# A change to a kernel

A Trainium2 kernel in raw Bass. Each change is traced through the code before it is run; then its result is given, and at the end why.

## The inputs

From the reference program:

~~~python
D_MODEL = 1024
BATCH = 1
SEQ = 256
DEPTH = 1
CHUNK = 64
RNN_WIDTH = 1024
RNN_BLOCKS = 16
RNN_BLOCK_DIM = RNN_WIDTH // RNN_BLOCKS
CONV_WIDTH = 4
LRU_C = 8.0
FOX_HEADS = 16
FOX_HEAD_DIM = 64
FOX_WIDTH = FOX_HEADS * FOX_HEAD_DIM
QUERY_BLOCK = 128
N_BRANCHES = 2
IN_COLS = 2 * RNN_WIDTH + 3 * FOX_WIDTH + FOX_HEADS + N_BRANCHES * D_MODEL
N_EXPERTS = 32
TOP_K = 4
D_FF = 1024
SWIGLU_LIMIT = 7.0
SWIGLU_ALPHA = 1.702
RMS_EPS = 1e-6
kernel_name = "hybrid_rglru_fox_moe_block"
_drawn_inputs = setup_inputs
def setup_inputs(seed: int = 0) -> dict:
    key = jax.random.key(seed)
    ks = jax.random.split(key, 24)
    f32 = jnp.float32
    nrm = lambda k, shape, scale: jax.random.normal(k, shape, f32) * scale
    u = jax.random.uniform(ks[9], (RNN_WIDTH,), f32, 0.9, 0.999)
    sig_l = u ** (1.0 / LRU_C)
    lru_lambda = jnp.log(sig_l) - jnp.log1p(-sig_l)
    return {
        "x": nrm(ks[0], (BATCH, SEQ, D_MODEL), 1.0),
        "g_mix": 1.0 + nrm(ks[1], (D_MODEL,), 0.02),
        "w_in": nrm(ks[2], (D_MODEL, IN_COLS), D_MODEL ** -0.5),
        "conv_w": nrm(ks[3], (CONV_WIDTH, RNN_WIDTH), CONV_WIDTH ** -0.5),
        "conv_b": nrm(ks[4], (RNN_WIDTH,), 0.01),
        "w_rg": nrm(ks[5], (RNN_BLOCKS, RNN_BLOCK_DIM, RNN_BLOCK_DIM), RNN_BLOCK_DIM ** -0.5),
        "b_rg": nrm(ks[6], (RNN_WIDTH,), 0.01),
        "w_ig": nrm(ks[7], (RNN_BLOCKS, RNN_BLOCK_DIM, RNN_BLOCK_DIM), RNN_BLOCK_DIM ** -0.5),
        "b_ig": nrm(ks[8], (RNN_WIDTH,), 0.01),
        "lru_lambda": lru_lambda,
        "b_f": 2.0 + nrm(ks[10], (FOX_HEADS,), 0.1),
        "w_lru_out": nrm(ks[11], (RNN_WIDTH, D_MODEL), RNN_WIDTH ** -0.5),
        "w_fox_out": nrm(ks[12], (FOX_WIDTH, D_MODEL), FOX_WIDTH ** -0.5),
        "w_o": nrm(ks[13], (D_MODEL, D_MODEL), D_MODEL ** -0.5),
        "g_ffn": 1.0 + nrm(ks[14], (D_MODEL,), 0.02),
        "w_router": nrm(ks[15], (D_MODEL, N_EXPERTS), D_MODEL ** -0.5),
        "b_router": nrm(ks[16], (N_EXPERTS,), 0.01),
        "w_gate_up": nrm(ks[17], (N_EXPERTS, D_MODEL, 2 * D_FF), D_MODEL ** -0.5),
        "b_gate_up": nrm(ks[18], (N_EXPERTS, 2 * D_FF), 0.01),
        "w_down": nrm(ks[19], (N_EXPERTS, D_FF, D_MODEL), D_FF ** -0.5),
        "b_down": nrm(ks[20], (N_EXPERTS, D_MODEL), 0.01),
        "g_final": 1.0 + nrm(ks[21], (D_MODEL,), 0.02),
    }
def setup_inputs(seed=0):
    import zlib
    import numpy as np
    out = dict(_drawn_inputs(seed))
    spreads = {}
    factors = {'b_rg': 26.616, 'b_ig': 25.74, 'b_gate_up': 8.0, 'b_down': 8.0, 'g_final': 20.972}
    for name, (base, spread) in spreads.items():
        noise = np.random.default_rng([zlib.crc32(name.encode()), seed]).standard_normal(out[name].shape)
        drawn = base * np.exp(spread * noise) if base else spread * noise
        out[name] = __import__('jax').numpy.asarray(drawn.astype(out[name].dtype))
    for name, factor in factors.items():
        out[name] = (out[name] * factor).astype(out[name].dtype)
    return out
~~~

## The kernel

This version passes the check below. Parts that the changes do not touch are left out, as marked.

~~~python
import math
from contextlib import ExitStack
import numpy as np
import concourse.bass as bass
from concourse import mybir
F32 = mybir.dt.float32
F32R = mybir.dt.float32r
I32 = mybir.dt.int32
ALU = mybir.AluOpType
ACT = mybir.ActivationFunctionType
AX = mybir.AxisListType
P = 128
S, D = 256, 1024
TT = S // P
KT = D // P
HEADS, HD = 16, 64
F_REST, F_ROWS = 96, 112
N_EXP, TOP_K, FF = 32, 4, 1024
CONV = 4
RMS_EPS = 1e-6
LRU_C = 8.0
LIMIT, ALPHA = 7.0, 1.702
MASKED = -1e30
BIG = 3.0e38
CC = 256
CHUNK = 2048
MIX_RING = 8
SLOTS = 64
ROUNDS = S // SLOTS
PAIRS = N_EXP // 2
GU_CHUNKS, DN_CHUNKS = KT, KT // 2
EXP_CHUNKS = GU_CHUNKS + DN_CHUNKS
ALL_CHUNKS = N_EXP * EXP_CHUNKS
C_LRU, C_K, C_Q, C_V, C_LG, C_GL, C_GF, C_WL, C_WF, C_WO = (4 * i for i in range(10))
MIX_CHUNKS = 40
W_IN_COL = {C_LRU: 0, C_K: 3072, C_Q: 2048, C_V: 4096, C_LG: 1024, C_GL: 5136, C_GF: 6160}
F_COL = 5120
assert MIX_CHUNKS % MIX_RING == 0
def together(e0):
    return [(e, c) for lo, hi in ((0, GU_CHUNKS), (GU_CHUNKS, EXP_CHUNKS)) for e in (e0, e0 + 1) for c in range(lo, hi)]
ORDER = together(0) + [(e, c) for e in range(2, N_EXP - 2) for c in range(EXP_CHUNKS)] + together(N_EXP - 2)
PLACE = {ec: q for q, ec in enumerate(ORDER)}
SCRATCH = 1024
N_PLACES = 23
PAIR_AT = [1, 3, 5, 7, 9, 21, 19, 11, 13, 15, 17]
SINGLES = 12
QUAD_AT = [7, 19, 11, 15, 1]
FIRST = [0] + [p + i for p in PAIR_AT for i in range(2)]
QUAD_FROM, QUAD_TO = EXP_CHUNKS * 8, EXP_CHUNKS * (N_EXP - 4)
def plan():
    loads = [(h, 1, FIRST[h % N_PLACES]) for h in range(N_PLACES + 1 + SINGLES)]
    for turn, h in enumerate(range(N_PLACES + 1 + SINGLES, QUAD_FROM, 2)):
        loads.append((h, 2, PAIR_AT[(turn + SINGLES // 2) % len(PAIR_AT)]))
    for turn, h in enumerate(range(QUAD_FROM, ALL_CHUNKS, 4)):
        p = QUAD_AT[turn % len(QUAD_AT)]
        loads += [(h, 4, p)] if h < QUAD_TO else [(h, 2, p), (h + 2, 2, p + 2)]
    h, _, p = loads.pop()
    return loads + [(h, 1, p), (h + 1, 1, p + 1)]
LOADS = plan()
BY_HALVES = range(N_PLACES - 4, N_PLACES)
AFTER, COUNT, LOAD_OF, PLACE_OF, TOTAL = [], [], {}, {}, [0] * N_PLACES
_last = {}
for _i, (_h, _n, _p) in enumerate(LOADS):
    AFTER.append(max((_last.get(_p + _m, -1) for _m in range(_n))))
    TOTAL[_p] += 2 if _i in BY_HALVES else 1
    COUNT.append(TOTAL[_p])
    for _m in range(_n):
        _last[_p + _m] = _h + _m
        LOAD_OF[_h + _m], PLACE_OF[_h + _m] = _i, _p + _m
EARLY = {20: 0, 24: 1, 32: 2, 36: 3}
NVEC = 72
V_GMIX, V_CONVW, V_CONVB, V_BRG, V_BIG, V_LAM, V_GFFN = 0, 8, 40, 48, 56, 64, 72
def hybrid_block(nc, x, g_mix, w_in, conv_w, conv_b, w_rg, b_rg, w_ig, b_ig, lru_lambda, b_f,
                 w_lru_out, w_fox_out, w_o, g_ffn, w_router, b_router, w_gate_up, b_gate_up,
                 w_down, b_down, g_final, out):
    ctx = ExitStack()
    with ctx:
        def sb(name, shape, dt=F32):
            return ctx.enter_context(nc.sbuf_tensor(name, shape, dt))
        def bank(name):
            return ctx.enter_context(nc.psum_tensor(name, [P, 512], F32))
        def sem(name):
            return ctx.enter_context(nc.semaphore(name))
        def alias(name, shape, dt, at):
            return nc.alloc_sbuf_tensor_at(name, shape, dt, offset=at)
        BUF = 4 * CHUNK
        PADDED = 4 * KT * (S + CONV - 1)
# ... lines 88 to 90 left out
        def take(n=BUF):
            at = where[0]
            where[0] += n
            return at
        def room(name, n):
            sb(name, [P, n // 4])
            return nc.sbuf_base - n
# ... lines 98 to 112 left out
        XC = alias("XC", [P, KT, S], F32, xc_at)
        r_at, i_at = at["r"], at["i"]
        R = alias("R", [P, KT, S], F32, r_at)
        I = alias("I", [P, KT, S], F32, i_at)
        y_hi = alias("y_hi", [P, KT, S], F32R, r_at)
        y_lo = alias("y_lo", [P, KT, S], F32R, i_at)
        LG = alias("LG", [P, KT, S], F32, lg_at)
        Q = alias("Q", [P, KT, S], F32, q_at)
        K = alias("K", [P, KT, S], F32, k_at)
        V = alias("V", [P, TT, D], F32, v_at)
        gl_at = take()
        GL = alias("GL", [P, KT, S], F32, gl_at)
        GF = alias("GF", [P, KT, S], F32, lp_at)
        probs_at = room("probs", 2 * 4 * 2 * 3 * P)
        L = alias("L", [P, 2, 3 * P], F32, probs_at)
        PT = alias("PT", [P, 2, 3 * P], F32, probs_at + 4 * 2 * 3 * P)
# ... lines 129 to 149 left out
        def flat(t):
            return t[:, :, :].rearrange("p a b -> p (a b)")
# ... lines 152 to 165 left out
        def as_read(t):
            return t.rearrange("q t (m i n) -> q t m i n", m=2, i=4)
# ... lines 168 to 170 left out
        slot = [alias(f"slot{i}", [P, CHUNK], F32, p) for i, p in enumerate(place_at)]
# ... lines 172 to 176 left out
        def strips(c):
            return as_read(x2)[:, :, c // 2, :, c % 2 * 64:c % 2 * 64 + 64]
        def h2T_at(k):
            return x_sb[:, k % 2, k // 2 * S:(k // 2 + 1) * S] if k < KT - 2 else h2T_tail[:, k % 2, :]
# ... lines 181 to 191 left out
        actT = gate.rearrange("p (j h s) -> p j h s", h=2, s=SLOTS)
        actT_late = alias("actT_late", [P, 512], F32, bias_at)[:, :].rearrange("p (j h s) -> p j h s", h=2, s=SLOTS)
        Y = flat(x_sb)[:, 1536:2048]
# ... lines 195 to 201 left out
        EW = N_EXP + TOP_K
# ... lines 203 to 211 left out
        acc_pair = [ctx.enter_context(nc.psum_tensor(n, [P, 1024], F32)) for n in ("s", "pt")]
        ps, (pt, po) = ([both[:, 0:512], both[:, 512:1024]] for both in acc_pair)
        ga, gb = bank("ga"), bank("gb")
# ... lines 215 to 221 left out
        loaded = [sem(f"slot{i}_loaded") for i in range(N_PLACES)]
# ... lines 223 to 229 left out
        chunk_done = sem("chunk_done")
# ... lines 231 to 247 left out
                             "pt_ready", "o_psum", "o_evac"))
        sumsq2, sumsq2_ready, rms2, bgu_part_ready, bgu_split, rest_row_ready, h2T_psum, h2T_ready, router_psum, neg_top, exp_top, mask_ready, pos_psum = (
            sem(n) for n in ("sumsq2", "sumsq2_ready", "rms2", "bgu_part_ready", "bgu_split", "rest_row_ready", "h2T_psum", "h2T_ready", "router_psum", "neg_top",
                             "exp_top", "mask_ready", "pos_psum"))
        comb_ready, maxp_ready, maxT_psum, flag_ready = (
            sem(n) for n in ("comb_ready", "maxp_ready", "maxT_psum", "flag_ready"))
        sel_first, gathered_early, first_by_act, first_by_dve = sem("sel_first"), sem("gathered_early"), sem("first_by_act"), sem("first_by_dve")
        sel_ready, selw_ready, onehot_ready, gathered, hga_ready, hgb_ready, gate_ready, up_ready, sig_ready, glu_ready, act_ready = (
            sem(n) for n in ("sel_ready", "selw_ready", "onehot_ready", "gathered", "hga_ready", "hgb_ready", "gate_ready",
                             "up_ready", "sig_ready", "glu_ready", "act_ready"))
        selw_transposed, selwt_ready, act_transposed, actT_ready, y_ready, scattered = (
            sem(n) for n in ("selw_transposed", "selwt_ready", "act_transposed", "actT_ready", "y_ready",
                             "scattered"))
        moe_round = sem("moe_round")
        bdn_split, table_sets, h2T_last, marked = sem("bdn_split"), sem("table_sets"), sem("h2T_last"), sem("marked")
        sumsq3, rms3, final_ready, out_stored = (sem(n) for n in ("sumsq3", "rms3", "final_ready", "out_stored"))
        block = ctx.enter_context(nc.Block())
        def mixer_chunk_src(c):
            g = c // 4 * 4
            if g == C_V:
                pair, half = divmod(c - g, 2)
                col = W_IN_COL[g] + pair * 2 * CC
                return w_in[half * D // 2:(half + 1) * D // 2, col:col + 2 * CC].rearrange("(k p) n -> p k n", p=P)
            if g in W_IN_COL:
                w, col = w_in, W_IN_COL[g] + (c - g) * CC
            else:
                w, col = {C_WL: w_lru_out, C_WF: w_fox_out, C_WO: w_o}[g], (c - g) * CC
            return w[:, col:col + CC].rearrange("(k p) n -> p k n", p=P)
        @block.sync
        def _(sp):
            for t in range(TT):
                sp.dma_start(x_sb[:, t, :], x[0, t * P:(t + 1) * P, :]).then_inc(x_loaded[t], 16)
            def load_src(e, c, n):
                if c < GU_CHUNKS:
                    rows, i0 = w_gate_up[bass.ds(e, 1), c // 4 * 4 * P:(c // 4 + 1) * 4 * P, :], c % 4
                else:
                    j, i0 = divmod(c - GU_CHUNKS, 2)
                    rows = w_down[bass.ds(e, 1), 4 * j * P:4 * (j + 1) * P, :]
                return rows.rearrange("e (p i) n -> p (e i n)", i=4)[:, i0 * CHUNK:(i0 + n) * CHUNK]
            def mix_split(c):
                sp.wait_ge(lo_front_ready, c + 1)
                sp.wait_ge(lo_back_ready, c + 1)
            free_after = {mix_at[i]: (lambda c=MIX_CHUNKS - MIX_RING + i: mix_split(c)) for i in range(MIX_RING)}
            free_after[at["spare"]] = free_after[at["spare2"]] = lambda: None
            free_after[lg_at] = lambda: sp.wait_ge(ylru_ready, 1)
            free_after[k_at] = lambda: sp.wait_ge(s_psum, HEADS)
            free_after[v_at] = lambda: sp.wait_ge(o_psum, HEADS)
            free_after[q_at] = lambda: (sp.wait_ge(o_hi_ready, 2), sp.wait_ge(o_lo_ready, 2))
            free_after[hl_at] = lambda: sp.wait_ge(chunk_done, C_WF + 4)
            free_after[lp_at] = lambda: sp.wait_ge(merged_ready, 5)
            free_after[xc_at] = lambda: (sp.wait_ge(m_hi_ready, 5), sp.wait_ge(m_lo_ready, 5))
            free_after[whi_at[0]] = free_after[wlo_at[0]] = lambda: sp.wait_ge(chunk_done, MIX_CHUNKS - 1)
            def load_expert(load):
                h, n, p = LOADS[load]
                e, c = ORDER[h]
                if AFTER[load] < 0:
                    free_after[place_at[p]]()
                else:
                    sp.wait_ge(chunk_done, MIX_CHUNKS + AFTER[load] + 1)
                to = {1: slot, 2: pairs, 4: quads}[n][p]
                if n < 4 or c < GU_CHUNKS:
                    sp.dma_start(to[:, :], load_src(e, c, n)).then_inc(loaded[p], 16)
                else:
                    sp.dma_start(to[:, :].rearrange("p (m x) -> p m x", m=2),
                                 w_down[bass.ds(e, 1), :, :].rearrange("e (m p i) n -> p (e m) (i n)", m=2, p=P)).then_inc(loaded[p], 16)
            for c in range(MIX_CHUNKS):
                if c == 4:
# ... lines 315 to 332 left out
                        for h in range(2):
                            sp.dma_start(bd[HD * h:HD * h + HD, :, HD * h:HD * h + HD], heads[h]).then_inc(gatew_loaded, 16)
            load_expert(len(EARLY))
            for i in range(4):
                sp.dma_start(bgu_raw[i * N_EXP:(i + 1) * N_EXP, :].rearrange("e (q n) -> e q n", q=2),
                             b_gate_up.rearrange("e (q h n) -> h e q n", q=2, h=2)[i // 2]).then_inc(late_loaded, 16)
            for i in range(4):
                sp.dma_start(bdn_raw[i * N_EXP:(i + 1) * N_EXP, :], b_down[:, i // 2 * 512:(i // 2 + 1) * 512]).then_inc(late_loaded, 16)
            for load in range(len(EARLY) + 1, BY_HALVES[0]):
                load_expert(load)
            for part in range(2):
                if part == 0:
                    sp.wait_ge(half_chunk, 3)
                else:
                    sp.wait_ge(chunk_done, MIX_CHUNKS)
                for load in BY_HALVES:
                    h, _, p = LOADS[load]
                    cols = slice(part * CHUNK // 2, (part + 1) * CHUNK // 2)
                    sp.dma_start(slot[p][:, cols], load_src(*ORDER[h], 1)[:, cols]).then_inc(loaded[p], 16)
            for load in range(N_PLACES, len(LOADS)):
                load_expert(load)
            sp.wait_ge(chunk_done, MIX_CHUNKS + N_PLACES + 1)
            sp.dma_start(gfin_b, g_final.rearrange("(a n) -> a n", a=1).broadcast_to([P, D])).then_inc(gfin_loaded, 16)
            sp.wait_ge(flag_ready, 1)
            over = sp.value_load(flag_i[0:1, 0:1], min_val=0, max_val=1)
            with sp.If(over > 0):
                sp.wait_ge(chunk_done, MIX_CHUNKS + ALL_CHUNKS)
                with sp.Fori(1, ROUNDS) as r:
                    with sp.Fori(0, N_EXP) as e:
                        for c in range(EXP_CHUNKS):
                            sp.wait_ge(chunk_done, r * ALL_CHUNKS + e * EXP_CHUNKS + (MIX_CHUNKS + c - EXP_CHUNKS + 1))
                            sp.dma_start(slot[spill + c][:, :], load_src(e, c, 1)).then_inc(loaded[spill + c], 16)
            sp.end_ifs()
            for t in range(TT):
                for h in range(2):
                    sp.wait_ge(final_ready, 2 * t + h + 1)
                    sp.dma_start(out[0, t * P:(t + 1) * P, h * 512:(h + 1) * 512],
                                 yo[:, t, h * 512:(h + 1) * 512]).then_inc(out_stored, 16)
            sp.wait_ge(out_stored, 16 * TT * 2)
        @block.gpsimd
        def _(g):
            steps = [0]
            def link(ins):
                steps[0] += 1
                ins.then_inc(gp_step, 1)
                g.wait_ge(gp_step, steps[0])
# ... lines 379 to 418 left out
        def _(act):
            steps = [0]
            def link(ins):
                steps[0] += 1
                ins.then_inc(act_step, 1)
                act.wait_ge(act_step, steps[0])
# ... lines 425 to 435 left out
            def evac(c):
                g, j = c // 4 * 4, c % 4
                act.wait_ge(chunk_done, c + 1)
                src = pj[c % 2][:, :].rearrange("p (a s) -> p a s", a=2)
                if g == C_V:
# ... lines 441 to 449 left out
            def split(c):
                act.wait_ge(mix_loaded[c % MIX_RING], 16 * (c // MIX_RING + 1))
                if c >= 2:
                    act.wait_ge(chunk_done, c - 1)
                act.activation(w_hi[c % 2][:, :, :], mix[c % MIX_RING].rearrange("p (k n) -> p k n", k=KT),
                               ACT.Identity).then_inc(hi_ready, 1)
            def after_chunk(c):
                if c + 2 < MIX_CHUNKS:
                    split(c + 2)
                if c < C_WL:
                    evac(c)
            def first_tap(c):
                act.wait_ge(pad_ready, 1)
                act.wait_ge(act_evac, c + 1)
                for j in (2 * c, 2 * c + 1):
                    act.activation(XC[:, j, :], lru_pad[:, j, 0:S], ACT.Identity, scale=vec[:, V_CONVW + j:V_CONVW + j + 1],
                                   bias=vec[:, V_CONVB + j:V_CONVB + j + 1]).then_inc(tap_ready, 1)
# ... lines 467 to 475 left out
            split(2)
            act.wait_ge(chunk_done, 1)
            act.activation(lru_pad[:, 0, CONV - 1:], pj[0][:, 0:S], ACT.Identity)
            act.activation(lru_pad[:, 1, CONV - 1:], gb[:, 0:S], ACT.Identity).then_inc(act_evac, 1)
            act.wait_ge(hT_lo_ready, 4)
            for j in range(KT):
# ... lines 482 to 547 left out
            for j in range(3):
                after_chunk(C_WF + j)
                act.wait_ge(chunk_done, C_WF + j + 1)
                act.wait_ge(merged_ready, j + 1)
                act.activation(y_hi[:, 2 * j:2 * j + 2, :], mg[:, 2 * j:2 * j + 2, :], ACT.Identity).then_inc(m_hi_ready, 1)
# ... lines 553 to 597 left out
            def hg_copy(p):
                act.wait_ge(gathered, p * 2 + 1)
                for k in range(KT // 2):
                    ins = act.activation(hg[:, k, :, :], ga[:, k * P:(k + 1) * P].rearrange("p (i s) -> p i s", i=2), ACT.Identity,
                                         scale=gain[:, k // 4, k % 4:k % 4 + 1])
                ins.then_inc(hga_ready, 1)
            def sigmoid_of(n):
                act.wait_ge(gate_ready, n + 1)
                act.activation(sig, gate, ACT.Sigmoid, scale=ALPHA).then_inc(sig_ready, 1)
            def actT_copy(n, to=actT, src=pj[0]):
                act.wait_ge(act_transposed, n + 1)
                act.activation(to, src[:, :].rearrange("p (j h s) -> p j h s", h=2, s=SLOTS), ACT.Identity).then_inc(actT_ready, 1)
            def selWT_copy(p, src=pj[1]):
                act.wait_ge(selw_transposed, p + 1)
                act.activation(selWT, src[:, :].rearrange("p (i n) -> p i n", i=2), ACT.Identity).then_inc(selwt_ready, 1)
            def Y_copy(n, chunks=None):
                act.wait_ge(chunk_done, n * EXP_CHUNKS + (MIX_CHUNKS + EXP_CHUNKS) if chunks is None else chunks)
                act.activation(Y, gb[:, :], ACT.Identity).then_inc(y_ready, 1)
            def first_copy(j, ready):
                for k in (2 * j, 2 * j + 1):
                    ins = act.activation(hg[:, k, :, :], quarter_bank[j][:, k % 2 * P:(k % 2 + 1) * P].rearrange("p (i s) -> p i s", i=2),
                                         ACT.Identity, scale=gain[:, k // 4, k % 4:k % 4 + 1])
                    ins.then_inc(ready, 1)
# ... lines 621 to 647 left out
            actT_copy(N_EXP - 1)
            act.wait_ge(chunk_done, MIX_CHUNKS + ALL_CHUNKS - DN_CHUNKS)
            act.activation(Y, gb[:, :], ACT.Identity).then_inc(y_ready, 1)
            act.wait_ge(flag_ready, 1)
            over = act.value_load(flag_i[0:1, 0:1], min_val=0, max_val=1)
# ... lines 653 to 666 left out
            act.end_ifs()
            act.activation(stat[:, 60:61], epsc[:, 0:1], ACT.Sqrt).then_inc(rms3, 1)
            act.wait_ge(gfin_loaded, 16)
            for t in range(TT):
                act.wait_ge(scattered, TT * N_EXP - 1 + t)
                act.activation(junk[t], acc_pair[t][:, :], ACT.Square, accum_out=stat[:, 62 + t:63 + t]).then_inc(sumsq3, 1)
                act.wait_ge(sumsq3, t + 1)
                act.activation(stat[:, 64 + t:65 + t], stat[:, 62 + t:63 + t], ACT.Sqrt, scale=1.0 / D,
                               bias=epsc[:, 0:1]).then_inc(rms3, 1)
        @block.vector
        def _(dve):
            v = nc.vector
            steps = [0]
            def link(ins):
                steps[0] += 1
                ins.then_inc(dve_step, 1)
                dve.wait_ge(dve_step, steps[0])
# ... lines 684 to 694 left out
            for t in range(TT):
                v.tensor_scalar(xs[:, t, :], x_sb[:, t, :], stat[:, 4 + t:5 + t], None, ALU.mult).then_inc(xs_ready, 1)
            v.memset(lru_pad[:, :, 0:CONV - 1], 0.0).then_inc(pad_ready, 1)
            dve.wait_ge(vec_psum, 1)
# ... lines 699 to 701 left out
            def split_lower(c):
                dve.wait_ge(hi_ready, c + 1)
                src = mix[c % MIX_RING].rearrange("p (k n) -> p k n", k=KT)
                for half, ready in ((slice(0, KT // 2), lo_front_ready), (slice(KT // 2, KT), lo_back_ready)):
                    v.tensor_tensor(w_lo[c % 2][:, half, :], src[:, half, :], w_hi[c % 2][:, half, :].bitcast(F32),
                                    ALU.subtract).then_inc(ready, 1)
# ... lines 708 to 733 left out
            def half_log1p_start(e, y, w, q):
                link(v.tensor_scalar(w, e, 2.0, None, ALU.add))
                link(v.reciprocal(w, w))
                link(v.tensor_tensor(y, e, w, ALU.mult))
                link(v.tensor_tensor(w, y, y, ALU.mult))
                link(v.tensor_scalar(q, w, 1.0 / 15.0, None, ALU.mult))
            def half_log1p_end(y, w, q):
                for k in (13, 11, 9, 7, 5, 3):
                    link(v.scalar_tensor_tensor(q, q, 1.0 / k, w, ALU.add, ALU.mult))
                link(v.scalar_tensor_tensor(q, q, 1.0, y, ALU.add, ALU.mult))
            def decay(j):
                dve.wait_ge(ri_ready, 2 * j + 1)
                v.tensor_scalar(R[:, j, :], R[:, j, :], lam[:, 0, j:j + 1], None, ALU.mult).then_inc(loga_ready, 1)
# ... lines 747 to 791 left out
            def merge_lru(c):
                dve.wait_ge(gl_ready, 1)
                dve.wait_ge(chunk_done, C_WL + c + 1)
                v.tensor_tensor(mg[:, 2 * c:2 * c + 2, :], pj[c % 2][:, :].rearrange("p (a s) -> p a s", a=2),
                                GL[:, 2 * c:2 * c + 2, :], ALU.mult).then_inc(dve_evac, 1)
# ... lines 797 to 882 left out
            def build_onehot(p):
                v.tensor_tensor(onehot[:, :, :], pick[:, bass.ds(p * 2, 2)].unsqueeze(2).broadcast_to([P, 2, P]),
                                same_half[:, :].unsqueeze(1).broadcast_to([P, 2, P]), ALU.mult).then_inc(onehot_ready, 1)
# ... lines 886 to 894 left out
            def add_last(t):
                v.tensor_tensor(strips(3)[:, t, :, :].rearrange("q i n -> q n i"),
                                x_sb[:, t, 3 * CC:].rearrange("q (n i) -> q n i", i=4),
                                pj[1 - t][:, t * CC:(t + 1) * CC].rearrange("q (n i) -> q n i", i=4), ALU.add).then_inc(x2_last, 1)
            def copy_h2T(t):
                dve.wait_ge(h2T_psum, 4 + 2 * t)
                cols = slice(t * P, (t + 1) * P)
                v.tensor_copy(h2T_tail[:, :, cols], acc[1][1][:, :].rearrange("p (a b) -> p a b", a=2)[:, :, cols]).then_inc(h2T_last, 1)
            def sum_squares(t):
                dve.wait_ge(sumsq2, TT * 3 + t + 1)
                v.tensor_reduce(stat[:, 20 + t:21 + t], stat[:, 48 + 4 * t:52 + 4 * t], AX.X, ALU.add).then_inc(sumsq2_ready, 1)
            def rms_inverse(t):
                dve.wait_ge(rms2, t + 1)
                link(v.reciprocal(stat[:, 26 + t:27 + t], stat[:, 22 + t:23 + t]))
            def logits(t):
                dve.wait_ge(router_psum, t + 1)
                link(v.scalar_tensor_tensor(lg[:, t, TOP_K:], (ga, gb)[t][:, 0:N_EXP], stat[:, 26 + t:27 + t],
                                            brt[:, :], ALU.mult, ALU.add))
                link(v.max(top8[:, t, :], lg[:, t, :]))
            def mask(t):
                link(v.match_replace(rep[:, t, :], top8[:, t, :], lg[:, t, :], -BIG))
                v.tensor_tensor(msk[:, t, :], rep[:, t, TOP_K:], lg[:, t, TOP_K:], ALU.not_equal).then_inc(mask_ready, 1)
            def negate_top(t):
                v.tensor_scalar(stat[:, 30 + t:31 + t], top8[:, t, TOP_K:TOP_K + 1], -1.0, None, ALU.mult).then_inc(neg_top, 1)
            def positions(t):
                dve.wait_ge(mask_ready, t + 1)
                dve.wait_ge(pos_psum, t + 1)
                link(v.scalar_tensor_tensor(pos[:, t, :], pos_at[t], 1.0, msk[:, t, :], ALU.add, ALU.mult))
# ... lines 923 to 938 left out
            def combine_weights():
                dve.wait_ge(exp_top, TT)
                link(v.tensor_tensor(expw[:, :, :], expw[:, :, :], msk[:, :, :], ALU.mult))
                link(v.reduce_sum(stat[:, 32:34], expw[:, :, :], AX.X))
                link(v.reciprocal(stat[:, 34:36], stat[:, 32:34]))
                v.tensor_tensor(comb, expw[:, :, :], stat[:, 34:36].unsqueeze(2).broadcast_to([P, TT, N_EXP]), ALU.mult).then_inc(comb_ready, 1)
                dve.wait_ge(comb_ready, 1)
            def find_overflow():
                dve.wait_ge(maxT_psum, 1)
                link(v.reduce_max(flag[0:1, 0:1], po[0:1, 0:P], AX.X))
                link(v.tensor_scalar(flag[0:1, 1:2], flag[0:1, 0:1], float(SLOTS) + 0.5, None, ALU.is_gt))
                v.tensor_copy(flag_i[0:1, 0:1], flag[0:1, 1:2]).then_inc(flag_ready, 1)
            def select(p, t):
                for i in range(2):
                    e = 2 * p + i
                    ins = v.tensor_scalar(sel[:, t, i, :], iota[:, 0, :], pos[:, t, e:e + 1], stat[:, 26 + t:27 + t], ALU.is_equal,
                                          ALU.mult)
                return ins
            def build_sel(p):
                select(p, 0)
                select(p, 1).then_inc(sel_ready, 1)
            def weigh_sel(p):
                for t in range(TT):
                    for i in range(2):
                        e = 2 * p + i
                        ins = v.tensor_scalar(selW[:, t, i, :].rearrange("p (u s) -> p u s", u=2), iota[:, :, :], pos[:, t, e:e + 1],
                                              comb[:, t, e:e + 1], ALU.is_equal, ALU.mult)
                ins.then_inc(selw_ready, 1)
            def build_sel_at(p, marks):
                v.tensor_tensor(sel, iota[:, :, :].unsqueeze(1).broadcast_to([P, TT, 2, SLOTS]),
                                pos[:, :, bass.ds(p * 2, 2)].unsqueeze(3).broadcast_to([P, TT, 2, SLOTS]),
                                ALU.is_equal).then_inc(marked, 1)
                dve.wait_ge(marked, marks + 1)
                v.tensor_tensor(sel.rearrange("p t i s -> p t (i s)"), sel.rearrange("p t i s -> p t (i s)"),
                                stat[:, 26:28].unsqueeze(2).broadcast_to([P, TT, P]), ALU.mult).then_inc(sel_ready, 1)
            def weigh_sel_at(p, marks):
                wide = [P, 2, 2, SLOTS]
                halves = [selW[:, t, :, :].rearrange("p i (u s) -> p i u s", u=2) for t in range(TT)]
                for t in range(TT):
                    v.tensor_tensor(halves[t], iota[:, :, :].unsqueeze(1).broadcast_to(wide),
                                    pos[:, t, bass.ds(p * 2, 2)].unsqueeze(2).unsqueeze(3).broadcast_to(wide),
                                    ALU.is_equal).then_inc(marked, 1)
                dve.wait_ge(marked, marks + 3)
                for t in range(TT):
                    ins = v.tensor_tensor(halves[t], halves[t],
                                          comb[:, t, bass.ds(p * 2, 2)].unsqueeze(2).unsqueeze(3).broadcast_to(wide), ALU.mult)
                ins.then_inc(selw_ready, 1)
            def hg_copy(p):
                dve.wait_ge(gathered, p * 2 + 2)
                v.tensor_tensor(hg[:, KT // 2:, :, :].rearrange("p i e s -> p i (e s)"),
                                gb[:, :].rearrange("p (i n) -> p i n", i=4),
                                gain[:, 1, :].unsqueeze(2).broadcast_to([P, KT // 2, P]), ALU.mult).then_inc(hgb_ready, 1)
            def glu_of(n, chunks=None):
                dve.wait_ge(chunk_done, n * EXP_CHUNKS + (MIX_CHUNKS + GU_CHUNKS) if chunks is None else chunks)
                v.tensor_scalar(gate, pj[0][:, :], LIMIT, None, ALU.min).then_inc(gate_ready, 1)
                v.tensor_scalar(up, pj[1][:, :], LIMIT, -LIMIT, ALU.min, ALU.max).then_inc(up_ready, 1)
                dve.wait_ge(gate_ready, n + 1)
                dve.wait_ge(sig_ready, n + 1)
                v.tensor_tensor(gate, gate, sig, ALU.mult).then_inc(glu_ready, 1)
                dve.wait_ge(up_ready, n + 1)
                dve.wait_ge(glu_ready, n + 1)
                v.scalar_tensor_tensor(up, up, 1.0, gate, ALU.add, ALU.mult).then_inc(act_ready, 1)
# ... lines 1001 to 1008 left out
            def first_copy(j, ready):
                v.tensor_tensor(hg[:, 2 * j:2 * j + 2, :, :].rearrange("p k i s -> p k (i s)"),
                                quarter_bank[j][:, 0:2 * P].rearrange("p (k n) -> p k n", k=2),
                                gain[:, j // 2, j % 2 * 2:j % 2 * 2 + 2].unsqueeze(2).broadcast_to([P, 2, P]), ALU.mult).then_inc(ready, 1)
# ... lines 1013 to 1019 left out
            for n in range(N_EXP):
# ... lines 1021 to 1024 left out
                if n % 2 and p < PAIRS:
# ... lines 1026 to 1029 left out
                    weigh_sel(p)
                    dve.wait_ge(chunk_done, n * EXP_CHUNKS + (MIX_CHUNKS + GU_CHUNKS + 1))
                    build_onehot(p)
                if n == N_EXP - 1:
                    dve.wait_ge(chunk_done, MIX_CHUNKS + ALL_CHUNKS)
                    v.tensor_copy(Y_last, ga[:, :]).then_inc(y_ready, 1)
                    dve.wait_ge(flag_ready, 1)
                    over = dve.value_load(flag_i[0:1, 0:1], min_val=0, max_val=1)
            with dve.If(over > 0):
                with dve.Fori(1, ROUNDS) as r:
# ... lines 1040 to 1042 left out
                    with dve.Fori(0, PAIRS) as p:
                        pair, n = r * PAIRS + p, r * N_EXP + p * 2
                        dve.wait_ge(moe_round, r)
                        build_sel_at(p, pair * 3 - 3 * PAIRS)
                        dve.wait_ge(chunk_done, n * EXP_CHUNKS + MIX_CHUNKS)
                        build_onehot(p)
                        dve.wait_ge(selw_transposed, pair)
# ... lines 1050 to 1056 left out
            for t in range(TT):
                dve.wait_ge(rms3, t + 2)
                link(v.reciprocal(stat[:, 44 + t:45 + t], stat[:, 64 + t:65 + t]))
                for h in range(2):
                    v.scalar_tensor_tensor(yo[:, t, h * 512:(h + 1) * 512], acc[t][h][:, :], stat[:, 44 + t:45 + t],
                                           gfin_b[:, h * 512:(h + 1) * 512], ALU.mult, ALU.mult).then_inc(final_ready, 1)
        @block.tensor
        def _(pe):
            mm = nc.tensor.matmul
            pe.wait_ge(ident_ready, 1)
            def stay_awake(count, to=pj[1]):
                for _ in range(count):
                    mm(to[:, 0:P], ident[:, :], ident[:, :], start=True, stop=True)
            stay_awake(18)
            pe.wait_ge(rows_loaded, 112)
            for i in range(4):
                nc.tensor.transpose(ga[:, NVEC + 2 * i:NVEC + 2 * i + 2], g2[:, :].rearrange("m (n i) -> m i n", i=4)[:, i, :], ident[0:2, 0:2])
            nc.tensor.transpose(ga[:, 0:NVEC], rows[0:NVEC, :], ident[0:NVEC, 0:NVEC]).then_inc(vec_psum, 1)
            for j in range(KT):
                for t in range(TT):
# ... lines 1077 to 1084 left out
            def free_pj(c):
                if c - 2 >= C_WL:
                    pe.wait_ge(dve_evac, c - 1 - C_WL)
                elif c >= 2:
                    pe.wait_ge(act_evac, {C_V + 1: C_V, C_V + 2: C_V, C_V + 3: C_V, C_V + 4: C_V + 2}.get(c, c - 1))
            def v_chunk(c):
# ... lines 1091 to 1099 left out
                for t in range(TT):
                    for m in range(KT // 2):
# ... lines 1102 to 1104 left out
                        for n, (w, x_) in enumerate(((w_hi, hT_hi), (w_hi, hT_lo), (w_lo, hT_hi))):
                            last = mm(v_banks[pair][t][:, :], x_[:, k, t * P:(t + 1) * P],
                                      w[b][:, 2 * m:2 * m + 2, :].rearrange("p a n -> p (a n)"),
                                      start=(k == 0 and n == 0), stop=(k == KT - 1 and n == 2))
                last.then_inc(chunk_done, 1)
            def chunk(c):
                g = c // 4 * 4
# ... lines 1112 to 1119 left out
                for a, k in order:
# ... lines 1121 to 1135 left out
                    if c == C_WF + 3 and (a, k) == (0, KT - 1):
                        last.then_inc(half_chunk, 1)
                last.then_inc(chunk_done, 1)
            def first_chunk():
                pe.wait_ge(hi_ready, 1)
                for n, (w, x_) in enumerate(((w_hi, hT_hi), (w_lo, hT_hi), (w_hi, hT_lo))):
                    for a in range(2):
                        for k in range(KT):
# ... lines 1144 to 1151 left out
                            last = mm((pj[0], gb)[a][:, 0:S], w[0][:, k, a * P:(a + 1) * P], x_[:, k, :],
                                      start=(n == 0 and k == 0), stop=(n == 2 and k == KT - 1))
                last.then_inc(chunk_done, 1)
            first_chunk()
            for c in range(1, C_K):
# ... lines 1157 to 1164 left out
            def sum_f_parts():
                pe.wait_ge(f_parts_ready, 1)
                pe.wait_ge(pick_ready, 1)
                for r0 in range(0, P, 2 * HEADS):
                    last = mm(po[r0:r0 + 2 * HEADS, 0:S], pick[:, 0:2 * HEADS], f_parts, start=True, stop=True)
                last.then_inc(f_psum, 1)
# ... lines 1171 to 1232 left out
            def x2_transpose(c, tiles=range(TT)):
                pe.wait_ge(dve_evac, C_WO - C_WL + c // 2 + 2)
                if c >= 2:
                    pe.wait_ge(x2_last, tiles[0] + 1)
                for j in range(2):
                    for t in tiles:
                        last = nc.tensor.transpose(acc[c // 2][c % 2][:, j * S + t * P:j * S + (t + 1) * P],
                                                   x2[:, t, (2 * c + j) * P:(2 * c + j + 1) * P], ident[:, :])
                last.then_inc(h2T_psum, 1)
            def route(c, t):
                for k in (2 * c, 2 * c + 1):
                    last = mm((ga, gb)[t][:, 0:N_EXP], h2T_at(k)[:, t * P:(t + 1) * P], wr[:, k, :], start=(k == 0),
                              stop=(k == KT - 1))
                return last
            def last_chunk():
                b = (MIX_CHUNKS - 1) % 2
                pe.wait_ge(lo_front_ready, MIX_CHUNKS)
                free_pj(MIX_CHUNKS - 1)
                for t in range(TT):
                    for k in range(KT):
                        if t == 0 and k == KT // 2:
                            pe.wait_ge(lo_back_ready, MIX_CHUNKS)
                        if t == 0 and k == KT - 2:
                            pe.wait_ge(h2T_ready, 2)
# ... lines 1257 to 1269 left out
                        if k == (KT - 1, KT // 2 - 1)[t]:
                            last.then_inc(half_chunk, 1)
                last.then_inc(chunk_done, 1)
            for c in range(3):
                chunk(C_WO + c)
# ... lines 1275 to 1298 left out
            def transpose_max():
                pe.wait_ge(maxp_ready, 1)
                nc.tensor.transpose(po[0:1, 0:P], stat[:, 36:37], ident[:, :]).then_inc(maxT_psum, 1)
            def add_residual(t, h):
                mm(acc[t][h][:, :], ident[:, :], as_read(x2)[:, t, h, :, :].rearrange("q i n -> q n i"), start=False, stop=True,
                   skip_group_check=True)
            def gather_half(b):
                for k in range(b * KT // 2, (b + 1) * KT // 2):
                    for t in range(TT):
                        last = mm((ga, gb)[b][:, k % 4 * P:(k % 4 + 1) * P], x2[:, t, k * P:(k + 1) * P], sel[:, t, :, :],
                                  start=(t == 0), stop=(t == TT - 1))
                last.then_inc(gathered, 1)
            def gate_up_bias(i, start=True):
                for b in range(2):
                    mm(pj[b][:, :], onehot[:, i, :], bgu[:, b * 512:(b + 1) * 512], start=start, stop=False, skip_group_check=not start)
            def gate_up(i, chunk_at, pair=None, between=None):
                if pair != 0:
                    gate_up_bias(i)
                for c in range(GU_CHUNKS):
                    w = chunk_at(c)
                    if between:
                        between(c)
                    if pair == 0 and c == 3:
                        gather_quarter(2)
                        gather_quarter(3)
                    if pair == 0 and c % 4 < 2:
                        pe.wait_ge(first_by_act, c // 2 + c % 2 + 1)
                    elif pair == 0 and c % 2 == 0:
                        pe.wait_ge(first_by_dve, c // 4 + 1)
                    if pair == 0 and c == 2:
                        pe.wait_ge(bgu_split, 1)
                        pe.wait_ge(onehot_ready, 1)
                        gate_up_bias(0, start=False)
                    if c == KT // 2 and pair:
                        pe.wait_ge(hgb_ready, pair)
                    for q in range(4):
                        h = SLOTS * (q % 2)
                        last = mm(pj[q // 2][h:h + SLOTS, :], hg[:, c, i, :], w[:, q * 512:(q + 1) * 512],
                                  start=(pair == 0 and c == 0), stop=(c == GU_CHUNKS - 1), skip_group_check=(pair == 0))
                    last.then_inc(chunk_done, 1)
            def transpose_selW(to=pj[1]):
                for i in range(2):
                    for t in range(TT):
                        last = nc.tensor.transpose(to[:, (i * TT + t) * P:(i * TT + t + 1) * P], selW[:, t, i, :], ident[:, :])
                last.then_inc(selw_transposed, 1)
            def transpose_act(to=pj[0]):
                for j in range(4):
                    last = nc.tensor.transpose(to[:, j * P:(j + 1) * P],
                                               up.rearrange("p (r i) -> p i r", i=4)[:, j, :], ident[:, :])
                last.then_inc(act_transposed, 1)
            def down_bias(i, to=gb):
                mm(to[:, :], onehot[:, i, :], bdn[:, :], start=True, stop=False)
            def down(i, chunk_at, actT=actT, to=gb, which=range(DN_CHUNKS)):
                for c in which:
                    w = chunk_at(GU_CHUNKS + c)
                    for a in range(2):
                        f = 2 * c + a
                        for q in range(2):
                            h = SLOTS * q
                            last = mm(to[h:h + SLOTS, :], actT[:, f % 4, f // 4, :],
                                      w[:, a * D + q * 512:a * D + (q + 1) * 512], start=False, stop=(f == KT - 1))
                    last.then_inc(chunk_done, 1)
            def scatter(i, t, first=False, Y=Y):
                for q in range(2):
                    h = SLOTS * q
                    last = mm(acc[t][q][:, :], selWT[h:h + SLOTS, i, t * P:(t + 1) * P], Y[h:h + SLOTS, :],
                              start=first, stop=True, skip_group_check=True)
                last.then_inc(scattered, 1)
            def gather_tile(t):
                for j in range(2):
                    for k in (2 * j, 2 * j + 1):
                        last = mm(quarter_bank[j][:, k % 2 * P:(k % 2 + 1) * P], x2[:, t, k * P:(k + 1) * P], sel[:, t, :, :],
                                  start=(t == 0 and k % 2 == 0), stop=(t == TT - 1), skip_group_check=True)
                    if t == TT - 1:
                        last.then_inc(gathered_early, 1)
            def gather_quarter(j):
                for k in (2 * j, 2 * j + 1):
                    for t in range(TT):
                        last = mm(quarter_bank[j][:, k % 2 * P:(k % 2 + 1) * P], x2[:, t, k * P:(k + 1) * P], sel[:, t, :, :],
                                  start=(t == 0), stop=(t == TT - 1))
                last.then_inc(gathered, 1)
            pe.wait_ge(sel_first, 1)
            gather_tile(0)
            pe.wait_ge(sel_ready, 1)
            gather_tile(1)
            def chunk_of(n, c):
                h = PLACE[n, c]
                load = LOAD_OF[h]
                if h == LOADS[load][0]:
                    pe.wait_ge(loaded[PLACE_OF[h]], 16 * COUNT[load])
                first, n_halves, p = LOADS[load]
                return {1: slot, 2: pairs, 4: quads}[n_halves][p][:, bass.ts(h - first, CHUNK)]
            def early_transposes(c):
                if c == 2:
                    pe.wait_ge(act_ready, 1)
                    transpose_act(pt)
                if c == 4:
                    pe.wait_ge(flag_ready, 1)
                    pe.wait_ge(selw_ready, 1)
                    transpose_selW(po)
            gate_up(0, lambda c: chunk_of(0, c), 0)
            pe.wait_ge(sel_ready, 2)
            gather_half(0)
            transpose_max()
            pe.wait_ge(gate_ready, 1)
            pe.wait_ge(up_ready, 1)
            gate_up(1, lambda c: chunk_of(1, c), between=early_transposes)
            pe.wait_ge(bdn_split, 1)
            pe.wait_ge(actT_ready, 1)
            down_bias(0)
            down(0, lambda c: chunk_of(0, c), actT_first)
# ... lines 1410 to 1414 left out
            for t in range(TT):
                scatter(0, t, True)
            pe.wait_ge(actT_ready, 2)
            pe.wait_ge(hgb_ready, 1)
            down_bias(1)
            down(1, lambda c: chunk_of(1, c))
            for n in range(2, N_EXP - 1):
                p, i = divmod(n, 2)
                def chunk_at(c):
                    return chunk_of(n, c)
                if i == 0:
# ... lines 1426 to 1442 left out
                pe.wait_ge(act_ready, n + 1)
                transpose_act()
                scatter(1 - i, 1)
                if n == N_EXP - 2:
                    break
                pe.wait_ge(actT_ready, n + 1)
                if i == 1 and p + 1 < PAIRS:
                    pe.wait_ge(hgb_ready, p + 1)
                down_bias(i)
                down(i, chunk_at)
                if 20 <= n < 20 + 2 * TT:
                    add_residual((n - 20) // 2, n % 2)
            pe.wait_ge(actT_ready, N_EXP - 1)
            pe.wait_ge(selwt_ready, PAIRS)
            gate_up(1, lambda c: chunk_of(N_EXP - 1, c))
            down_bias(0)
            down(0, lambda c: chunk_of(N_EXP - 2, c), actT_late, which=range(0, 2))
            pe.wait_ge(act_ready, N_EXP)
            transpose_act()
            down(0, lambda c: chunk_of(N_EXP - 2, c), actT_late, which=range(2, 4))
            down_bias(1, ga)
            pe.wait_ge(y_ready, N_EXP - 1)
            scatter(0, 0)
            pe.wait_ge(actT_ready, N_EXP)
            down(1, lambda c: chunk_of(N_EXP - 1, c), to=ga)
            scatter(0, 1)
            over = pe.value_load(flag_i[0:1, 0:1], min_val=0, max_val=1)
            pe.wait_ge(y_ready, N_EXP)
            for t in range(TT):
                scatter(1, t, Y=Y_last)
            with pe.If(over > 0):
                with pe.Fori(1, ROUNDS) as r:
                    with pe.Fori(0, PAIRS) as p:
                        pair = r * PAIRS + p
                        pe.wait_ge(sel_ready, pair + 1)
                        gather_half(0)
                        gather_half(1)
                        pe.wait_ge(hga_ready, pair)
                        pe.wait_ge(hgb_ready, pair)
                        pe.wait_ge(onehot_ready, pair + 1)
                        for i in range(2):
                            n = r * N_EXP + p * 2 + i
                            def chunk_at(c):
                                pe.wait_ge(loaded[spill + c], n * 16 + 16 * (TOTAL[spill + c] - N_EXP + 1))
                                return slot[spill + c][:, :]
                            gate_up(i, chunk_at)
# ... lines 1489 to 1492 left out
                            transpose_act()
                            pe.wait_ge(actT_ready, n + 1)
                            pe.wait_ge(selwt_ready, pair + 1)
                            down_bias(i)
# ... lines 1497 to 1501 left out
_INS = ["x", "g_mix", "w_in", "conv_w", "conv_b", "w_rg", "b_rg", "w_ig", "b_ig", "lru_lambda", "b_f", "w_lru_out",
        "w_fox_out", "w_o", "g_ffn", "w_router", "b_router", "w_gate_up", "b_gate_up", "w_down", "b_down", "g_final"]
def kernel(**inputs):
# ... lines 1505 to 1508 left out
    for name in _INS:
        a = np.ascontiguousarray(inputs[name])
        arrays[f"in_{name}"] = a
        args.append(nc.dram_tensor(f"in_{name}", a.shape, mybir.dt.from_np(a.dtype), kind="ExternalInput").ap())
    out = nc.dram_tensor("out_0", inputs["x"].shape, F32, kind="ExternalOutput").ap()
# ... lines 1514 to 1517 left out
~~~

## The check

Each version is built for the chip and then run in the instruction-level simulator with its race detector on. The run must end, and the outputs must be finite and agree with the reference within bounds. A version can fail by a data race, a semaphore race, a deadlock, NaN or inf, wrong values, a read of memory that it has not written, or a refusal by the build. The simulator fills memory that was never written with NaN and refuses most reads of bytes that still belong to an earlier tile.

## Change 1, to the kernel above

~~~diff
--- before.py
+++ after.py
@@ -53,9 +53,13 @@
         loads.append((h, 2, PAIR_AT[(turn + SINGLES // 2) % len(PAIR_AT)]))
     for turn, h in enumerate(range(QUAD_FROM, ALL_CHUNKS, 4)):
         p = QUAD_AT[turn % len(QUAD_AT)]
-        loads += [(h, 4, p)] if h < QUAD_TO else [(h, 2, p), (h + 2, 2, p + 2)]
-    h, _, p = loads.pop()
-    return loads + [(h, 1, p), (h + 1, 1, p + 1)]
+        if h < QUAD_TO:
+            loads.append((h, 4, p))
+        elif h < ALL_CHUNKS - 2 * DN_CHUNKS:
+            loads += [(h, 2, p), (h + 2, 2, p + 2)]
+        else:
+            loads += [(h + m, 1, p + m) for m in range(4)]
+    return loads
 LOADS = plan()
 BY_HALVES = range(N_PLACES - 4, N_PLACES)
 AFTER, COUNT, LOAD_OF, PLACE_OF, TOTAL = [], [], {}, {}, [0] * N_PLACES
@@ -260,7 +264,8 @@
                              "scattered"))
         moe_round = sem("moe_round")
         bdn_split, table_sets, h2T_last, marked = sem("bdn_split"), sem("table_sets"), sem("h2T_last"), sem("marked")
-        sumsq3, rms3, final_ready, out_stored = (sem(n) for n in ("sumsq3", "rms3", "final_ready", "out_stored"))
+        sumsq3, rms3, final_ready, out_stored, end_loaded = (
+            sem(n) for n in ("sumsq3", "rms3", "final_ready", "out_stored", "end_loaded"))
         block = ctx.enter_context(nc.Block())
         def mixer_chunk_src(c):
             g = c // 4 * 4
@@ -349,8 +354,13 @@
                     h, _, p = LOADS[load]
                     cols = slice(part * CHUNK // 2, (part + 1) * CHUNK // 2)
                     sp.dma_start(slot[p][:, cols], load_src(*ORDER[h], 1)[:, cols]).then_inc(loaded[p], 16)
-            for load in range(N_PLACES, len(LOADS)):
+            for load in range(N_PLACES, len(LOADS) - 1):
                 load_expert(load)
+            h, _, p = LOADS[-1]
+            sp.wait_ge(chunk_done, MIX_CHUNKS + AFTER[-1] + 1)
+            for part, landed in enumerate((loaded[p], end_loaded)):
+                cols = slice(part * CHUNK // 2, (part + 1) * CHUNK // 2)
+                sp.dma_start(slot[p][:, cols], load_src(*ORDER[h], 1)[:, cols]).then_inc(landed, 16)
             sp.wait_ge(chunk_done, MIX_CHUNKS + N_PLACES + 1)
             sp.dma_start(gfin_b, g_final.rearrange("(a n) -> a n", a=1).broadcast_to([P, D])).then_inc(gfin_loaded, 16)
             sp.wait_ge(flag_ready, 1)
@@ -1348,11 +1358,13 @@
                 last.then_inc(act_transposed, 1)
             def down_bias(i, to=gb):
                 mm(to[:, :], onehot[:, i, :], bdn[:, :], start=True, stop=False)
-            def down(i, chunk_at, actT=actT, to=gb, which=range(DN_CHUNKS)):
+            def down(i, chunk_at, actT=actT, to=gb, which=range(DN_CHUNKS), second_half=None):
                 for c in which:
                     w = chunk_at(GU_CHUNKS + c)
                     for a in range(2):
                         f = 2 * c + a
+                        if second_half and f == KT - 1:
+                            second_half()
                         for q in range(2):
                             h = SLOTS * q
                             last = mm(to[h:h + SLOTS, :], actT[:, f % 4, f // 4, :],
@@ -1456,15 +1468,16 @@
             pe.wait_ge(selwt_ready, PAIRS)
             gate_up(1, lambda c: chunk_of(N_EXP - 1, c))
             down_bias(0)
+            down_bias(1, ga)
             down(0, lambda c: chunk_of(N_EXP - 2, c), actT_late, which=range(0, 2))
             pe.wait_ge(act_ready, N_EXP)
             transpose_act()
             down(0, lambda c: chunk_of(N_EXP - 2, c), actT_late, which=range(2, 4))
-            down_bias(1, ga)
+            pe.wait_ge(actT_ready, N_EXP)
+            down(1, lambda c: chunk_of(N_EXP - 1, c), to=ga, which=range(0, 1))
             pe.wait_ge(y_ready, N_EXP - 1)
             scatter(0, 0)
-            pe.wait_ge(actT_ready, N_EXP)
-            down(1, lambda c: chunk_of(N_EXP - 1, c), to=ga)
+            down(1, lambda c: chunk_of(N_EXP - 1, c), to=ga, which=range(1, DN_CHUNKS), second_half=lambda: pe.wait_ge(end_loaded, 16))
             scatter(0, 1)
             over = pe.value_load(flag_i[0:1, 0:1], min_val=0, max_val=1)
             pe.wait_ge(y_ready, N_EXP)
~~~

### Trace

1. The diff, hunk by hunk.
   - `plan()`: pairs up to `ALL_CHUNKS - 2 * DN_CHUNKS`, then eight single loads. This changes `LOADS`, `AFTER`, `COUNT`, `TOTAL` and `LOAD_OF`.
   - Semaphores: one new, `end_loaded`.
   - Sync queue: the last load is issued as two half-width DMAs, on `loaded[p]` and `end_loaded`.
   - `down`: gains `second_half`, called at `f == KT - 1`.
   - PE tail: `down_bias(1, ga)` moves ahead of expert 30's down product. The `actT_ready` wait and chunk 0 of expert 31's down product move ahead of `scatter(0, 0)`. The rest waits `end_loaded`.

2. Plan arithmetic. `EXP_CHUNKS` = 12, `ALL_CHUNKS` = 384, `QUAD_FROM` = 96, `QUAD_TO` = 336. Turns 0..59 are quads, h = 96..332. Turns 60..69, h = 336..372, give pairs. The threshold is 376, so turns 70 and 71 give singles. Turn 70 has p = `QUAD_AT[0]` = 7: 376@7, 377@8, 378@9, 379@10. Turn 71 has p = 19: 380@19, 381@20, 382@21, 383@22. The old plan used the same eight places for the same eight chunks, so no byte moves to a different place.

3. Which chunks are these? `together(30)` puts expert 30 gate/up at 360..367, expert 31 gate/up at 368..375, expert 30 down at 376..379 and expert 31 down at 380..383. So `LOADS[-1]` = (383, 1, 22), with `ORDER[383]` = (31, 11).

4. Can a single load overwrite a chunk still in use? Places 7..10 last held turn 65, h = 356..359, as two pairs. AFTER is 357, 357, 359, 359. Places 19..22 last held turn 66, h = 360..363, so AFTER is 361, 361, 363, 363. `load_expert` waits `chunk_done >= MIX_CHUNKS + AFTER + 1`, and the last load writes the same formula with `AFTER[-1]` = 363, giving 40 + 364 = 404. Every reader of the old bytes has completed by then, since each chunk's last matmul carries the increment.

5. Are the counts on `loaded` right for places 8, 10, 20 and 22, which are now load bases? `TOTAL[_p]` rises with each load at that base, and `chunk_of` waits `16 * COUNT[load]` when `h == LOADS[load][0]`, true for each single. Could an earlier DMA on the same semaphore still be in flight? Earlier increments of `loaded[8]` come only from initial singles, whose chunks were consumed after the full wait. `loaded[7]` last rose for 356, also waited before chunk 357 ended. The Trainium skill's DMA page warns about two DMAs in flight on one semaphore; none are here, as the two halves of 383 use different semaphores.

6. `BY_HALVES` is load indices 19..22, at places `FIRST[19..22]` = 15, 16, 17, 18. Those counts of two are not touched by the new tail.

7. Source of the halves. `load_src(31, 11, 1)` gives j = 1, i0 = 1: rows 512..1023 with four rows per partition, width 4096, columns 2048:4096. `cols` takes 0:1024, then 1024:2048. In `down`, c = 3, a = 0 reads `w[:, 0:1024]` and a = 1 reads `w[:, 1024:2048]`. The first half is guarded by `loaded[22]` inside `chunk_at`. Is the second guarded? f = 2 * 3 + 1 = 7 = `KT - 1` calls `pe.wait_ge(end_loaded, 16)` before either q matmul. The full 16 means all data landed. Closed.

8. The rare-path counts. In the first spill expert n = 32, and the wait is 512 + 16 * (TOTAL - 31) = 16 * (TOTAL + 1), one increment past the main path whatever TOTAL is. Place 22 gets one increment on `loaded` in the last load, and `TOTAL[22]` counts one. Spill DMAs start only after `chunk_done >= MIX_CHUNKS + ALL_CHUNKS`, so `end_loaded` has been met and both halves landed.

9. `down_bias(1, ga)` earlier: is bank `ga` still being read? Its last users are `gather_half(0)` of pair 15 and ACT's `hg_copy(15)`. Expert 30's gate/up reads `hg[:, 0..3]`, written by that copy. The PE wait on `hga_ready` falls in left-out lines, but expert 30's unchanged product needs it and lies before the new place. If the last `selW` transpose went through `ga` instead, `pe.wait_ge(selwt_ready, PAIRS)` stands ahead of the moved matmul. DVE next reads `ga` at `chunk_done` = 424. The operands `onehot[:, 1, :]` and `bdn` have no new writer before then.

10. Accumulation bits. `start=True` clears the bits of bank `ga` only; expert 30's open group is in `gb`, the transposes go to `pj[0]` and the scatters to `acc`. Nothing else starts in `ga` until chunk 383 ends, so the bias stays and every down matmul with `start=False` adds. Both 64-row strips were covered by the 128-row bias.

11. Does `pe.wait_ge(actT_ready, N_EXP)` before `scatter(0, 0)` form a cycle? ACT runs `actT_copy(N_EXP - 1)`, then waits `chunk_done` at 40 + 380 = 420, then copies `Y`. The copy needs `act_transposed` 32, which PE issues before this wait. PE then adds chunk 380 (count 421), and the `>=` wait for 420 still passes. `y_ready` 31 therefore arrives. No cycle.

12. Overlap in the new order. ACT's `Y` copy reads `gb` while PE writes `ga`: different banks. `actT`, an alias of `gate`, is written after `act_ready` 32, and expert 30 reads `actT_late`, so it is undisturbed. Chunk 380 reads `actT` after `actT_ready` 32.

13. Can DVE's `y_ready` increment meet the wait for 31 in ACT's place? DVE needs count 424. Chunks 381..383 are still issued after that wait, so it cannot.

14. Consumption order. PE takes 368..375, 376, 377, 378, 379, 380, then 381..383: ascending, with the total still 384 and scatters still 64. Sync's load waits ask for at most 404, reached inside expert 30's gate/up product, before any of 376..383 is needed. No load deadlock.

15. One more semaphore: the Trainium skill gives the 256 on the core, of which some are reserved. The printed declarations stay below that, though some lie in left-out lines. The half DMAs are plain same-dtype copies on the sync queue, 128 partitions, legal.

16. Weighing. The riskiest new access is the read of the upper half of `slot[22]` by f = 7, closed by `pe.wait_ge(end_loaded, 16)`. The early start in `ga` comes next, closed by the order of expert 30's gate/up product. No fault emerged, so the forecast is that the run passes.

Verdict before the run: it passes the check (chance of passing: 91 in 100).

### Result

The version passed the check.

## Why change 1 passed

A near version failed with a semaphore race:

~~~text
SemaphoreRace: PE (I-7921) waits for semaphore $130 slot22_loaded >= 48, which can be met by SP (I-579) (incremented it to 48) and also by SP (I-580) (incremented it to 64): on hardware the wait may pass after either.
~~~

From that version to this one (the hunks that bear on the fault; 2 others are left out):

~~~diff
--- before.py
+++ after.py
@@ -265,5 +265,6 @@
         moe_round = sem("moe_round")
         bdn_split, table_sets, h2T_last, marked = sem("bdn_split"), sem("table_sets"), sem("h2T_last"), sem("marked")
-        sumsq3, rms3, final_ready, out_stored = (sem(n) for n in ("sumsq3", "rms3", "final_ready", "out_stored"))
+        sumsq3, rms3, final_ready, out_stored, end_loaded = (
+            sem(n) for n in ("sumsq3", "rms3", "final_ready", "out_stored", "end_loaded"))
         block = ctx.enter_context(nc.Block())
         def mixer_chunk_src(c):
@@ -350,15 +351,15 @@
                 else:
                     sp.wait_ge(chunk_done, MIX_CHUNKS)
-                for load in BY_HALVES[:-1]:
+                for load in BY_HALVES:
                     h, _, p = LOADS[load]
                     cols = slice(part * CHUNK // 2, (part + 1) * CHUNK // 2)
                     sp.dma_start(slot[p][:, cols], load_src(*ORDER[h], 1)[:, cols]).then_inc(loaded[p], 16)
-            for load in range(N_PLACES, BY_HALVES[-1]):
+            for load in range(N_PLACES, len(LOADS) - 1):
                 load_expert(load)
-            h, _, p = LOADS[BY_HALVES[-1]]
-            sp.wait_ge(chunk_done, MIX_CHUNKS + AFTER[BY_HALVES[-1]] + 1)
-            for part in range(2):
+            h, _, p = LOADS[-1]
+            sp.wait_ge(chunk_done, MIX_CHUNKS + AFTER[-1] + 1)
+            for part, landed in enumerate((loaded[p], end_loaded)):
                 cols = slice(part * CHUNK // 2, (part + 1) * CHUNK // 2)
-                sp.dma_start(slot[p][:, cols], load_src(*ORDER[h], 1)[:, cols]).then_inc(loaded[p], 16)
+                sp.dma_start(slot[p][:, cols], load_src(*ORDER[h], 1)[:, cols]).then_inc(landed, 16)
             sp.wait_ge(chunk_done, MIX_CHUNKS + N_PLACES + 1)
             sp.dma_start(gfin_b, g_final.rearrange("(a n) -> a n", a=1).broadcast_to([P, D])).then_inc(gfin_loaded, 16)
@@ -1397,5 +1398,5 @@
                 load = LOAD_OF[h]
                 if h == LOADS[load][0]:
-                    pe.wait_ge(loaded[PLACE_OF[h]], 16 * (COUNT[load] - (load == BY_HALVES[-1])))
+                    pe.wait_ge(loaded[PLACE_OF[h]], 16 * COUNT[load])
                 first, n_halves, p = LOADS[load]
                 return {1: slot, 2: pairs, 4: quads}[n_halves][p][:, bass.ts(h - first, CHUNK)]
@@ -1467,6 +1468,4 @@
             pe.wait_ge(selwt_ready, PAIRS)
             gate_up(1, lambda c: chunk_of(N_EXP - 1, c))
-            def last_half():
-                pe.wait_ge(loaded[PLACE_OF[ALL_CHUNKS - 1]], 16 * COUNT[BY_HALVES[-1]])
             down_bias(0)
             down_bias(1, ga)
~~~

The riskiest new access is the read of chunk 383 in `slot[22]`, which now arrives as two half-width DMAs issued back to back. `chunk_of` waits `16 * COUNT[load]` on `loaded[22]`. The place had two earlier single loads (h = 12 and 35), so this is 3 * 16 = 48, and only the first half can raise the semaphore to it. The second half increments `end_loaded`, and `second_half` waits `pe.wait_ge(end_loaded, 16)` before f = 7, the first matmul that reads `w[:, 1024:2048]`.

The near version put both halves on `loaded[p]`, with waits at 48 and 64. The message names `slot22_loaded >= 48` and two increments in flight, to 48 and to 64. The deciding rule is in the message: the wait may pass after either. The Trainium skill's DMA page gives the mechanism: engines finish independently, so early completions of a second DMA can fill the count of the first.

The other half loads, in `BY_HALVES`, also share one semaphore per place. There `COUNT` is 2 and the only wait is for both halves.

The bias moved into `ga` stays in the sum because later matmuls there use `start=False`, and `scatter(0, 0)` still follows `pe.wait_ge(y_ready, N_EXP - 1)`. ACT needs only 420 on `chunk_done`, reached before the added chunk.

On a chip. No chip run of this version is shown, and a pass in the simulator leaves that open.

The trace in hindsight. The forecast was right. Step 5 decided it ("the two halves of 383 use different semaphores"), with step 7 placing the `end_loaded` wait before f = 7.

Step 4 is false twice. "AFTER is 357, 357, 359, 359" should be 356, 357, 358, 359, and "AFTER is 361, 361, 363, 363" should be 360, 361, 362, 363. `_last[_p + _m] = _h + _m` records each place separately, and a single load takes only its own. The last value, 363, and the wait of 404 stand, and so does the safety.

Step 9 rested partly on left-out lines for the `hga_ready` wait and the target of the last `selW` transpose. The pass settles for the simulator that `ga` was free there. The overflow path of step 8 is not shown to have run.

To carry over. When one load is split into two DMAs whose halves are awaited separately, check that no second DMA increments the semaphore of the first wait unless that increment is ordered after the wait or after the first DMA's completion. One wait for the full total of both may share it.
